# A change to a kernel

A Trainium2 kernel in Tile. Each change is traced through the code before it is run; then its result is given, and at the end why.

## The inputs

From the reference program:

~~~python
D_MODEL = 1024
BATCH = 1
SEQ = 512
DEPTH = 2
N_MIXERS = 2
N_GLA_LAYERS = (DEPTH + 1) // 2
N_SWA_LAYERS = DEPTH // 2
GLA_HEADS = 4
GLA_DK = D_MODEL // 2
GLA_DV = D_MODEL
GLA_HK = GLA_DK // GLA_HEADS
GLA_HV = GLA_DV // GLA_HEADS
GLA_GATE_RANK = 16
GLA_GATE_NORMALIZER = 16.0
GLA_CHUNK = 64
GLA_IN = 2 * GLA_DK + 2 * GLA_DV + GLA_GATE_RANK
SWA_HEAD_DIM = 64
SWA_Q_HEADS = D_MODEL // SWA_HEAD_DIM
SWA_GROUP = 8
SWA_KV_HEADS = SWA_Q_HEADS // SWA_GROUP
SWA_WINDOW = 128
SWA_BLOCK = SWA_WINDOW
SWA_IN = (SWA_Q_HEADS + 2 * SWA_KV_HEADS) * SWA_HEAD_DIM
D_FF = 4 * D_MODEL
NORM_EPS = 1e-6
POOL_WINDOWS = (2, 4, 8, 16)
POOL_GROUP = D_MODEL // 8
POOL_WIDTH = POOL_GROUP * len(POOL_WINDOWS)
SSM_D_INNER = D_MODEL
SSM_HEAD_DIM = 64
SSM_HEADS = SSM_D_INNER // SSM_HEAD_DIM
SSM_GROUPS = 2
SSM_STATE = 128
SSM_CONV = 4
SSM_CHUNK = 128
SSM_CONV_DIM = SSM_D_INNER + 2 * SSM_GROUPS * SSM_STATE
EVEN_IN = POOL_WIDTH + SSM_D_INNER + SSM_CONV_DIM + SSM_HEADS
def setup_inputs(seed=0):
    out = dict(first_inputs(seed))
    for name, value in second_inputs(seed + 1).items():
        if name != "x":
            out[name + "_2"] = value
    return out
def setup_inputs(seed=0):
    import zlib
    import numpy as np
    out = dict(_drawn_inputs(seed))
    spreads = {}
    factors = {'gla_b_gate_up': 8.0,
     'swa_sinks': 7.274,
     'pool_scale_2': 3.714,
     'conv_b_2': 8.0,
     'd_skip_2': 8.0,
     'ssm_norm_w_2': 4.522,
     'q_norm_w_2': 8.0,
     'kv_norm_w_2': 5.023,
     'fgate_b_2': 29.944}
    for name, (base, spread) in spreads.items():
        noise = np.random.default_rng([zlib.crc32(name.encode()), seed]).standard_normal(out[name].shape)
        drawn = base * np.exp(spread * noise) if base else spread * noise
        out[name] = __import__('jax').numpy.asarray(drawn.astype(out[name].dtype))
    for name, factor in factors.items():
        out[name] = (out[name] * factor).astype(out[name].dtype)
    return out
~~~

## The kernel

This version passes the check below. Parts that the changes do not touch are left out, as marked.

~~~python
import numpy as np
import concourse.bass as bass
import concourse.tile as tile
from concourse import mybir
F32 = mybir.dt.float32
BF16 = mybir.dt.bfloat16
F32R = mybir.dt.float32r
U32 = mybir.dt.uint32
AF = mybir.ActivationFunctionType
ALU = mybir.AluOpType
P, T, D, NT = 128, 512, 1024, 4
NEG = -1.0e30
ALPHA = 4.0 ** 0.25
GLA_IN, SWA_IN, EVEN_IN, ODD_IN, DFF, DFF2 = 3088, 1280, 3088, 2344, 4096, 2816
def _consts():
# ... lines 16 to 25 left out
    add = lambda keep: np.where(keep, 0.0, NEG).astype(np.float32)
# ... lines 27 to 140 left out
class Net:
    def __init__(self, tc, I, out, weights, stack):
        self.tc, self.nc, self.I, self.out, self.W = tc, tc.nc, I, out, weights
        pool = lambda name, bufs, **k: stack.enter_context(tc.tile_pool(name=name, bufs=bufs, **k))
        self.pw = pool("w", 1)
        self.ps = pool("ps", 4, space=bass.MemoryType.PSUM)
# ... lines 147 to 156 left out
        self.ident = self.c("ident")
# ... lines 158 to 171 left out
    def bank(self, tag):
        return self.ps.tile([P, 512], F32, tag=tag, name=self.nm("ps" + tag), bufs=4)
    def big(self, dt=F32R):
        return self.pw.tile([P, 8, T], dt, tag="T", name=self.nm("T"), bufs=6)
    def s(self, dt=F32):
        return self.pw.tile([P, 512], dt, tag="s", name=self.nm("s"), bufs=8)
    def w(self, dt=F32):
        return self.pw.tile([P, 512], dt, tag="w", name=self.nm("w"), bufs=12)
    def sm(self, n=16, bufs=12):
        return self.pw.tile([P, 16], F32, tag="sm", name=self.nm("sm"), bufs=bufs)[:, :n]
    def junk(self):
        return self.pw.tile([P, 512], BF16, tag="junk", name=self.nm("junk"), bufs=1)
    def small(self):
        b = self.pw.tile([P, 56], F32, tag="small", name=self.nm("small"), bufs=1)
# ... lines 186 to 188 left out
    def bcast(self, name):
        b = self.pw.tile([P, D], F32, tag="wb", name=self.nm("wb"), bufs=2)
        r = BROWS.index(name)
        self.nc.gpsimd.dma_start(b, self.I["bvec"][r : r + 1, :].to_broadcast([P, D]))
        return b
    def split(self, hi, lo, src, scale=None, bias=None):
        nc = self.nc
        if bias is not None:
            nc.scalar.activation(hi, src, AF.Identity, bias=bias)
            nc.vector.scalar_tensor_tensor(out=lo, in0=src, scalar=bias, in1=hi.bitcast(F32), op0=ALU.add, op1=ALU.subtract)
# ... lines 199 to 201 left out
        else:
            nc.scalar.copy(hi, src)
            nc.vector.tensor_tensor(out=lo, in0=src, in1=hi.bitcast(F32), op=ALU.subtract)
    def mm(self, out, a, b, first, last):
        self.nc.tensor.matmul(out, a, b, start=first, stop=last)
    def mm3(self, out, ah, al, bh, bl, first, last):
        self.mm(out, ah, bh, first, False)
        self.mm(out, ah, bl, False, False)
        self.mm(out, al, bh, False, last)
    def unit(self, stream, parts, l, rows, ku, scale=None):
        nc = self.nc
        off, w = self.W.block(stream, parts, l, rows, ku)
        n = ku * w
        raw = self.pw.tile([P, 1024], F32, tag="raw", name=self.nm("raw"), bufs=2)[:, :n]
        hi = self.pw.tile([P, 1024], F32R, tag="whi", name=self.nm("whi"), bufs=4)[:, :n]
        lo = self.pw.tile([P, 1024], F32R, tag="wlo", name=self.nm("wlo"), bufs=4)[:, :n]
        nc.sync.dma_start(raw, self.I["w_" + stream][off : off + P * n].rearrange("(p c) -> p c", p=P))
        if scale is None:
            self.split(hi, lo, raw)
        else:
            for k in range(ku):
                c = slice(k * w, (k + 1) * w)
                self.split(hi[:, c], lo[:, c], raw[:, c], scale=scale(rows[k * P] // P))
        return hi, lo, w
    def units(self, stream, parts, l, korder, scale=None, rowmap=None):
# ... lines 227 to 230 left out
        for i in range(0, len(korder), ku):
            ks = korder[i : i + ku]
            rows = np.concatenate([np.arange(k * P, (k + 1) * P) for k in ks])
            if rowmap is not None:
                rows = rowmap[rows]
            yield (ks,) + self.unit(stream, parts, l, rows, len(ks), scale)
    def gemm_a(self, stream, l, tiles, xT, evac, scale=None, halves=False, K=8, tag="g"):
# ... lines 238 to 242 left out
        if halves:
            us = list(us)
            xT.trace(2)
            for th in range(2):
                tok = slice(256 * th, 256 * th + 256)
                for i in range(0, N, 2):
                    b = self.bank("ga"[(i // 2) % 2])
                    for j in range(i, min(i + 2, N)):
                        r = b[: ws[j], 256 * (j - i) : 256 * (j - i) + 256]
                        for ks, wh, wl, w in us:
                            for q, k in enumerate(ks):
                                cc = slice(q * w + o[j], q * w + o[j + 1])
                                self.mm3(r, wh[:, cc], wl[:, cc], hi[:, k, tok], lo[:, k, tok], k == 0, k == K - 1)
# ... lines 256 to 259 left out
        bs = [self.bank(tag) for _ in tiles]
        for ks, wh, wl, w in us:
            def one(j, q, k):
                cc = slice(q * w + o[j], q * w + o[j + 1])
# ... lines 264 to 273 left out
    def gemm_b(self, stream, l, parts, xT, evac, scale=None, tokens=False, K=8, tag="g"):
# ... lines 275 to 277 left out
        def one(b, t, q, k, wh, wl, w):
            tok = slice(t * P, t * P + P)
            cc = slice(q * w, q * w + w)
            self.mm(b[:, :w], hi[:, k, tok], wh[:, cc], k == 0, False)
            self.mm(b[:, :w], hi[:, k, tok], wl[:, cc], False, False)
            self.mm(b[:, :w], lo[:, k, tok], wh[:, cc], False, k == K - 1)
        if tokens:
            us = list(us)
            xT.trace(2)
            for t in range(NT):
                b = self.bank("g")
# ... lines 289 to 294 left out
        bs = [self.bank(tag) for _ in range(NT)]
# ... lines 296 to 305 left out
    def out_gemm(self, stream, src, l, K, act, bound, scale=None, rowmap=None, order1=None):
        banks = {}
        for half in range(2):
# ... lines 309 to 311 left out
            bs = [self.bank("ga"[half]) for _ in range(NT)]
# ... lines 313 to 315 left out
            def one(t, k, q, wh, wl, w):
                ah, al = act(k, t)
                cc = slice(q * w, q * w + w)
                self.mm(bs[t], ah, wh[:, cc], k == order[0], False)
                self.mm(bs[t], ah, wl[:, cc], False, False)
                self.mm(bs[t], al, wh[:, cc], False, k == order[-1])
# ... lines 322 to 333 left out
    def units_late(self, stream, parts, l, korder, scale=None, rowmap=None):
        w = sum(len(c) for _, c in parts)
        ku = 1024 // w
        for i in range(0, len(korder), ku):
            ks = korder[i : i + ku]
            rows = np.concatenate([np.arange(k * P, (k + 1) * P) for k in ks])
            mapped = rows if rowmap is None else rowmap[rows]
# ... lines 341 to 347 left out
    def rstd(self, ss, n, eps, cols=1):
        r = self.sm(cols)
        self.nc.gpsimd.tensor_scalar(out=r, in0=ss, scalar1=1.0 / n, scalar2=eps, op0=ALU.mult, op1=ALU.add)
        r2 = self.sm(cols)
        self.nc.gpsimd.tensor_tensor(out=r2, in0=r, in1=self.half[:, :cols], op=ALU.pow)
        return r2
    def sumsq2(self, a, b):
        nc = self.nc
        ss = self.sm(2)
        for i, src in enumerate((a, b)):
            nc.scalar.activation(self.junk(), src, AF.Square, accum_out=ss[:, i : i + 1])
        s1 = self.sm(1)
        nc.gpsimd.tensor_tensor(out=s1, in0=ss[:, 0:1], in1=ss[:, 1:2], op=ALU.add)
        return self.rstd(s1, D, 1e-6)
    def to_xT(self, t, halves, xT):
        nc = self.nc
        hi, lo = xT
        tok = slice(t * P, t * P + P)
        for h in range(2):
            b = self.bank("ga"[h])
            for i in range(4):
                nc.tensor.transpose(b[:, i * P : i * P + P], halves[h][:, i * P : i * P + P], self.ident)
            ks = slice(4 * h, 4 * h + 4)
            self.split(hi[:, ks, tok], lo[:, ks, tok], b.rearrange("p (k c) -> p k c", k=4))
    def pre(self, t, xT, norm):
# ... lines 373 to 375 left out
        if norm:
            r = self.sumsq2(*hs)
            ys = []
            for h in range(2):
                y = self.w()
                nc.vector.tensor_scalar(out=y, in0=hs[h], scalar1=r, scalar2=None, op0=ALU.mult)
                ys.append(y)
            hs = ys
        xT.pend.append(lambda: self.to_xT(t, hs, xT))
    def post_rms(self, t, pa, pb, wb, bo=None):
        nc = self.nc
        hs = [pa, pb]
        if bo is not None:
            for h in range(2):
                f = self.w()
                nc.vector.tensor_tensor(out=f, in0=hs[h], in1=bo[:, 512 * h : 512 * h + 512], op=ALU.add)
                hs[h] = f
        r = self.sumsq2(*hs)
        for h in range(2):
            c = slice(512 * h, 512 * h + 512)
            m = self.w()
            nc.vector.scalar_tensor_tensor(out=m, in0=hs[h], scalar=r, in1=wb[:, c], op0=ALU.mult, op1=ALU.mult)
            nc.vector.tensor_tensor(out=self.x[t][:, c], in0=self.x[t][:, c], in1=m, op=ALU.add)
    def post_ln(self, t, pa, pb, g, b):
        nc = self.nc
        x = self.x[t]
        st = self.sm(12)
        for h, p in enumerate((pa, pb)):
            c = slice(512 * h, 512 * h + 512)
            nc.vector.scalar_tensor_tensor(out=x[:, c], in0=x[:, c], scalar=ALPHA, in1=p, op0=ALU.mult, op1=ALU.add)
            nc.vector.bn_stats(st[:, 6 * h : 6 * h + 6], x[:, c])
        mv = self.sm(2)
        nc.vector.bn_aggr(mv, st.rearrange("p (a b) -> p a b", a=2))
        r = self.rstd(mv[:, 1:2], 1.0, 1e-5)
        nc.vector.scalar_tensor_tensor(out=x, in0=x, scalar=mv[:, 0:1], in1=g, op0=ALU.subtract, op1=ALU.mult)
        nc.vector.scalar_tensor_tensor(out=x, in0=x, scalar=r, in1=b, op0=ALU.mult, op1=ALU.add)
# ... lines 412 to 429 left out
    def start(self, norm):
        xT = self.new_xT()
        for t in range(NT):
            (self.nc.scalar if t % 2 else self.nc.sync).dma_start(self.x[t], self.I["x"][t * P : t * P + P, :])
# ... lines 434 to 436 left out
    def ffn(self, xT, kind, l, post, nxt):
# ... lines 438 to 443 left out
        col = lambda n: np.arange(n * P, n * P + P)
        for g in range(8 if mlp else 11):
            if mlp:
                tiles = [("mlp_w_up", col(4 * g + j)) for j in range(4)]
# ... lines 448 to 451 left out
            else:
                tiles = [(s, col(2 * g + j)) for s in ("ffn_w_gate_2", "ffn_w_up_2") for j in range(2)]
# ... lines 454 to 462 left out
        bs = {(hf, t): self.bank("ga"[hf]) for hf in range(2) for t in range(NT)}
        def one(hf, t, k, ah, al, wh, wl):
            tok = slice(t * P, t * P + P)
            self.mm(bs[hf, t], ah[:, tok], wh, k == 0, False)
            self.mm(bs[hf, t], ah[:, tok], wl, False, False)
            self.mm(bs[hf, t], al[:, tok], wh, False, k == K - 1)
# ... lines 469 to 471 left out
        for i in range(K // 2):
            hl = []
            for k in (2 * i, 2 * i + 1):
                hh, ll = self.w(F32R), self.w(F32R)
                self.split(hh, ll, h(k))
                hl.append((hh, ll))
            rows = np.arange(2 * i * P, 2 * i * P + 2 * P)
            for hf in range(2):
                wh, wl, w = self.unit(stream, [(src, np.arange(512) + 512 * hf)], l, rows, 2)
                for q in range(2):
                    a = (2 * i + q, hl[q][0], hl[q][1], wh[:, q * w : q * w + w], wl[:, q * w : q * w + w])
                    if i >= K // 2 - 2:
                        late.append((hf, a))
# ... lines 485 to 492 left out
    def gla(self, xT, post, nxt):
# ... lines 494 to 498 left out
        nc.gpsimd.dma_start(wraw, self.I["wg3"])
        w3 = self.w(F32R)
        nc.scalar.copy(w3, wraw)
# ... lines 502 to 510 left out
        def ev_glr(j, b, t0, t1):
            nc.scalar.copy(g3[0:16], b)
            nc.scalar.copy(g3[64:80], b)
            nc.vector.tensor_tensor(out=g3[32:48], in0=b, in1=g3[0:16].bitcast(F32), op=ALU.subtract)
        def gates():
            la = []
            for t in range(NT):
                z = self.bank("a")
                self.mm(z, g3[:, t * P : t * P + P], w3, True, True)
                a = self.w()
                nc.scalar.activation(a, z, AF.Abs)
                nc.scalar.activation(a, a, AF.Exp, scale=-1.0)
                nc.scalar.activation(a, a, AF.Ln, bias=one)
                nc.vector.scalar_tensor_tensor(out=a, in0=z, scalar=0.0, in1=a, op0=ALU.min, op1=ALU.subtract)
                la.append(a)
            for h in range(4):
                b = self.bank("a")
                for t in range(NT):
                    self.mm(b[:, t * P : t * P + P], la[t][:, h * P : h * P + P], self.c("tri64"), True, True)
                E[h], Ei[h] = self.s(), self.s()
                nc.scalar.activation(E[h], b, AF.Exp)
                nc.scalar.activation(Ei[h], b, AF.Exp, scale=-1.0)
                dec[h] = self.sm(8)
                nc.gpsimd.tensor_copy(dec[h], E[h].rearrange("p (n c) -> p n c", c=64)[:, :, 63])
        def ev_qk(names):
            def ev(j, b, t0, t1):
                kind, h = names[j]
                if kind == "q":
                    nc.vector.scalar_tensor_tensor(out=E[h], in0=b, scalar=float(128 ** -0.5), in1=E[h], op0=ALU.mult, op1=ALU.mult)
# ... lines 540 to 545 left out
        def v_half(i, tokens=False):
            def ev(t, b):
                nc.scalar.copy(vv[:, t, 512 * i : 512 * i + 512], b)
# ... lines 549 to 553 left out
        def head(h):
            qd, ki = E[h], Ei[h]
            hc = slice(256 * h, 256 * h + 256)
            ke = self.w()
            r64 = lambda a: a.rearrange("p (n c) -> p n c", c=64)
            nc.gpsimd.tensor_tensor(out=r64(ke), in0=r64(ki), in1=dec[h].unsqueeze(2).to_broadcast([P, 8, 64]), op=ALU.mult)
            qz = []
            for c in range(2):
# ... lines 562 to 564 left out
                nc.gpsimd.tensor_copy(v4(z), v4(qd))
                qz.append(z)
            b = self.bank("a")
            for t in range(NT):
                nc.tensor.transpose(b[:, t * P : t * P + P], ke[:, t * P : t * P + P], self.ident)
            keT = self.w()
            nc.scalar.copy(keT, b)
            S = [self.w() for _ in range(4)]
            Sn = lambda n: S[(n - 1) // 2][:, ((n - 1) % 2) * 256 : ((n - 1) % 2) * 256 + 256]
            for n in range(7):
                if n % 2 == 0:
                    b = self.bank("a")
                r = b[:, (n % 2) * 256 : (n % 2) * 256 + 256]
                rows = slice(64 * (n % 2), 64 * (n % 2) + 64)
                self.mm(r, keT[rows, (n // 2) * P : (n // 2) * P + P], vv[rows, n // 2, hc], True, True)
                if n == 0:
                    nc.scalar.copy(Sn(1), r)
                else:
                    nc.vector.scalar_tensor_tensor(out=Sn(n + 1), in0=Sn(n), scalar=dec[h][:, n : n + 1], in1=r, op0=ALU.mult, op1=ALU.add)
            b = self.bank("a")
            for t in range(NT):
                self.mm(b[:, t * P : t * P + P], ki[:, t * P : t * P + P], qd[:, t * P : t * P + P], True, True)
            at = self.w()
            nc.gpsimd.memset(at, 0.0)
            r4 = lambda a: a.rearrange("p (t c) -> p t c", t=NT)
            nc.vector.copy_predicated(r4(at), self.c("tri64").bitcast(U32).unsqueeze(1).to_broadcast([P, NT, P]), r4(b))
            ss = self.sm(4)
            obs = []
            for t in range(NT):
                if t % 2 == 0:
                    ob = self.bank("a")
                    obs.append(ob)
                r = ob[:, (t % 2) * 256 : (t % 2) * 256 + 256]
                tok = slice(t * P, t * P + P)
                self.mm(r, at[:, tok], vv[:, t, hc], True, False)
                if t > 0:
                    self.mm(r, qz[0][:, tok], Sn(2 * t), False, False)
                self.mm(r, qz[1][:, tok], Sn(2 * t + 1), False, True)
                nc.scalar.activation(self.junk()[:, :256], r, AF.Square, accum_out=ss[:, t : t + 1])
            r_ = self.rstd(ss, 256, 1e-6, 4)
            on = []
            for t in range(NT):
                if t % 2 == 0:
                    on.append(self.w())
                c = slice((t % 2) * 256, (t % 2) * 256 + 256)
                nc.vector.scalar_tensor_tensor(out=on[-1][:, c], in0=obs[t // 2][:, c], scalar=r_[:, t : t + 1], in1=gg[:, t, hc], op0=ALU.mult, op1=ALU.mult)
            for j in range(2):
                b = self.bank("a")
                for t in range(NT):
                    c0 = (t % 2) * 256 + j * P
                    nc.tensor.transpose(b[:, t * P : t * P + P], on[t // 2][:, c0 : c0 + P], self.ident)
# ... lines 616 to 632 left out
    def swa(self, xT, post, nxt):
# ... lines 634 to 636 left out
        small = self.small()
        nsink = self.sm()
        nc.vector.tensor_scalar(out=nsink, in0=small[:, 0:16], scalar1=-1.0, scalar2=None, op0=ALU.mult)
# ... lines 640 to 642 left out
        def ev(names):
            def f(j, b, t0, t1):
                n = names[j]
                if n == "k":
                    self.split(kh[:, t0:t1], kl[:, t0:t1], b, bias=self.v("swab", 8))
                elif n == "v":
                    vT = self.w()[:, : t1 - t0]
                    nc.scalar.activation(vT, b, AF.Identity, bias=self.v("swab", 9))
                    p = self.bank("a")[:, : t1 - t0]
                    for c in range(0, t1 - t0, P):
                        nc.tensor.transpose(p[:, c : c + P], vT[:, c : c + P], self.ident)
                    self.split(vh[:, t0:t1], vl[:, t0:t1], p)
                else:
                    self.split(qh[:, n, t0:t1], ql[:, n, t0:t1], b, bias=self.v("swab", n))
            return f
# ... lines 658 to 664 stand in the diff
                p = self.s()
                ps.append(p)
                k0 = max(b - 1, 0) * P
                nk = b * P + P - k0
                for hh in range(2):
                    rows = slice(64 * hh, 64 * hh + 64)
                    r = bk[:, 256 * hh : 256 * hh + nk]
                    pr = p[:, 256 * hh : 256 * hh + nk]
                    qs = slice(b * P, b * P + P)
                    self.mm3(r, qh[rows, j, qs], ql[rows, j, qs], kh[rows, k0 : k0 + nk], kl[rows, k0 : k0 + nk], True, True)
# ... lines 675 to 677 left out
                    nc.vector.tensor_tensor_reduce(out=v(pr), in0=v(r), in1=m, scale=-0.125, scalar=nsink[:, 2 * j + hh : 2 * j + hh + 1],
                                                   op0=ALU.add, op1=ALU.min, accum_out=nm[:, i : i + 1])
                    nc.scalar.activation(pr, pr, AF.Exp, scale=-1.0, bias=nm[:, i : i + 1], accum_out=den[:, i : i + 1])
            es = self.sm(8)
            nc.vector.tensor_tensor(out=es.rearrange("p (b h) -> p b h", h=2), in0=nm.rearrange("p (b h) -> p b h", h=2),
                                    in1=small[:, 2 * j : 2 * j + 2].unsqueeze(1).to_broadcast([P, 4, 2]), op=ALU.add)
            nc.scalar.activation(es, es, AF.Exp)
            nc.vector.tensor_tensor(out=den, in0=den, in1=es, op=ALU.add)
            nc.vector.reciprocal(den, den)
            for b in range(4):
                for hh in range(2):
# ... lines 689 to 694 stand in the diff
                bk = self.bank("a")
                for hh in range(2):
                    c0 = 256 * hh
                    nc.tensor.transpose(bk[:, c0 : c0 + P], ps[kt][:, c0 + (P if kt else 0) : c0 + (P if kt else 0) + P], self.ident)
                    if kt < 3:
                        nc.tensor.transpose(bk[:, c0 + P : c0 + 256], ps[kt + 1][:, c0 : c0 + P], self.ident)
                pth, ptl = self.w(F32R), self.w(F32R)
                v = lambda a: a.rearrange("p (a c) -> p a c", a=2)[:, :, :nq]
                self.split(v(pth), v(ptl), v(bk))
                ks = slice(kt * P, kt * P + P)
                for hh in range(2):
                    r = o[hh][:, kt * P : kt * P + nq]
                    c = slice(256 * hh, 256 * hh + nq)
                    self.mm(r, vh[:, ks], pth[:, c], kt == 0, False)
                    self.mm(r, vh[:, ks], ptl[:, c], False, False)
                    self.mm(r, vl[:, ks], pth[:, c], False, kt == 3)
            for hh in range(2):
# ... lines 712 to 725 stand in the diff
        return xT2
    def even(self, xT, post, nxt):
        nc = self.nc
        src = "even_w_in_2"
        ar = np.arange
        small = self.small()
        tm = lambda a: a.rearrange("p a c -> p (a c)").rearrange("p (t c) -> p t c", t=NT)
        h8 = lambda a: a.rearrange("p (e c) -> p e c", c=64)
        b8 = lambda a: a.unsqueeze(2).to_broadcast([P, 8, 64])
        z, xs, ub = tm(self.big(F32)), None, None
        cst = self.w(F32R)
        identr, evmr, selr = cst[:, 0:128], cst[:, 128:256], cst[:64, 256:272]
        nc.gpsimd.memset(cst.bitcast(F32), 0.0)
        nc.scalar.copy(identr, self.ident)
        nc.scalar.copy(evmr, self.c("evm"))
        nc.scalar.copy(selr, self.c("sel")[:64])
        st = self.w(F32R)
# ... lines 743 to 750 stand in the diff
                nc.scalar.activation(z[:, t, 512 * i : 512 * i + 512], b, AF.Silu)
            self.gemm_b("ev_in", 0, [(src, 512 + 512 * i + ar(512))], xT, ev, tokens=tokens)
        def ev_dt(b):
            d = self.w()
            nc.scalar.activation(d[:16], b, AF.Identity, bias=self.v("dtb", 0)[:16])
            p = self.bank("a")
            for t in range(NT):
                nc.tensor.transpose(p[:, 16 * t : 16 * t + 16], d[:16, t * P : t * P + P], self.ident[:16, :16])
# ... lines 759 to 761 left out
            nc.scalar.activation(u, u, AF.Exp, scale=-1.0)
            V.tensor_scalar(out=s, in0=u, scalar1=2.0, scalar2=None, op0=ALU.add)
# ... lines 764 to 767 left out
            for n in (15, 13, 11, 9, 7, 5, 3):
                V.scalar_tensor_tensor(out=da, in0=da, scalar=1.0 / n, in1=u, op0=ALU.add, op1=ALU.mult)
            V.scalar_tensor_tensor(out=da, in0=da, scalar=1.0, in1=s, op0=ALU.add, op1=ALU.mult)
            V.tensor_scalar(out=u, in0=p[:, :64], scalar1=0.0, scalar2=0.5, op0=ALU.max, op1=ALU.mult)
            V.tensor_tensor(out=dt, in0=da, in1=u, op=ALU.add)
            V.tensor_scalar(out=dt, in0=dt, scalar1=2.0, scalar2=None, op0=ALU.mult)
            al = self.sm()
            nc.scalar.activation(al, small[:, 40:56], AF.Exp)
            r4 = lambda a: a.rearrange("p (t h) -> p t h", t=NT)
            V.scalar_tensor_tensor(out=r4(da), in0=r4(dt), scalar=-1.0, in1=al.unsqueeze(1).to_broadcast([P, NT, 16]), op0=ALU.mult, op1=ALU.mult)
            p = self.bank("a")
            acs, tot = p[:, 0:64], p[:, 64:128]
            self.mm(acs, self.c("tri"), da, True, True)
            self.mm(tot, self.c("ones").to_broadcast([P, P]), da, True, True)
            nc.scalar.activation(eacs, acs, AF.Exp)
            nc.scalar.activation(cd, tot, AF.Exp)
            V.tensor_scalar(out=nacs, in0=acs, scalar1=-1.0, scalar2=None, op0=ALU.mult)
            V.tensor_tensor(out=dst, in0=tot, in1=nacs, op=ALU.add)
            nc.scalar.activation(dst, dst, AF.Exp)
            p = self.bank("a")
            for t in range(NT):
                self.mm(p[:16, t * P : t * P + P], da[:, 16 * t : 16 * t + 16], self.c("tri"), True, True)
            nc.scalar.copy(st[0:16], p[:16])
            nc.vector.tensor_tensor(out=st[32:48], in0=p[:16], in1=st[0:16].bitcast(F32), op=ALU.subtract)
        def conv(n, b, out):
            nc.scalar.activation(out, b, AF.Identity, scale=self.v("convw", 36 + n), bias=self.v("convb", n))
            for i in (1, 2, 3):
                nc.vector.scalar_tensor_tensor(out=out[:, i:], in0=b[:, : T - i], scalar=self.v("convw", 12 * (3 - i) + n), in1=out[:, i:], op0=ALU.mult, op1=ALU.add)
            nc.scalar.activation(out, out, AF.Silu)
        def ev(names):
            def f(j, b, t0, t1):
                nonlocal xs, ub
# ... lines 800 to 802 left out
                elif n[0] == "B":
# ... lines 804 to 806 left out
                    p = self.bank("a")
                    for t in range(NT):
                        nc.tensor.transpose(p[:, t * P : t * P + P], Bm[g][:, t * P : t * P + P], self.ident)
                    Bt[g] = self.s()
                    nc.scalar.copy(Bt[g], p)
                elif n[0] == "C":
                    g = int(n[1])
                    Cm[g] = self.s()
                    conv(10 + g, b, Cm[g])
                    p = self.bank("a")
                    for t in range(NT):
                        c = slice(t * P, t * P + P)
                        self.mm(p[:, c], Bm[g][:, c], Cm[g][:, c], True, True)
                    cbT[g] = self.w()
                    nc.scalar.copy(cbT[g], p)
                elif n[0] == "x":
                    i = int(n[1])
                    if xs is None:
                        xs = tm(self.big(F32))
                    y = self.w()
                    conv(i, b, y)
                    p = self.bank("a")
                    for t in range(NT):
                        nc.tensor.transpose(p[:, t * P : t * P + P], y[:, t * P : t * P + P], self.ident)
                    nc.scalar.copy(xs[:, :, i * P : i * P + P], p.rearrange("p (t c) -> p t c", t=NT))
                else:
                    if ub is None:
                        ub = self.big(F32)
                    nc.scalar.copy(ub[:, int(n[1])], b)
            return f
        def proj(names):
            base = {"u": 0, "x": 1536, "B": 2560, "C": 2816}
# ... lines 839 to 844 stand in the diff
                cur = ub[:, g]
                for i in range(g + 1):
                    sh = 1 << i
                    nx = ub[:, 4 + (i + g) % 4]
                    nc.gpsimd.tensor_tensor(out=nx[:, sh:], in0=cur[:, sh:], in1=cur[:, : T - sh], op=ALU.add)
                    nc.gpsimd.tensor_copy(nx[:, :sh], cur[:, :sh])
                    cur = nx
                nc.vector.tensor_tensor(out=cur[:, :w_], in0=cur[:, :w_], in1=self.c("inv")[:, :w_], op=ALU.mult)
                nc.vector.tensor_scalar(out=cur[:, w_:], in0=cur[:, w_:], scalar1=1.0 / w_, scalar2=None, op0=ALU.mult)
                nc.vector.tensor_tensor(out=cur, in0=cur, in1=ub[:, g], op=ALU.subtract)
                p = self.bank("a")
# ... lines 856 to 928 stand in the diff
            tok = slice(t * P, t * P + P)
            return (yp[:, k, tok], yp[:, 4 + k, tok]) if k < 4 else (yT[0][:, k - 4, tok], yT[1][:, k - 4, tok])
        self.out_gemm("ev_out", "even_w_out_2", 0, 12, act, bound, scale=lambda k: self.v("evout", k), order1=list(range(4, 12)) + list(range(4)))
        return xT2
    def odd(self, xT, post, nxt):
        nc = self.nc
        src = "odd_w_in_2"
        ar = np.arange
        small = self.small()
        cst = self.w(F32R)
        selr, NF = cst[:, 0:16], self.w(F32R)
        nc.scalar.copy(selr, self.c("sel"))
# ... lines 941 to 947 left out
        def rope(a, tmp, t, n):
            a4 = a.rearrange("p n (two c) -> p n two c", two=2)
            t4 = tmp.rearrange("p (n two c) -> p n two c", n=n, two=2)
            b = lambda v: v.unsqueeze(1).unsqueeze(1).to_broadcast([P, n, 2, 16])
# ... lines 952 to 954 left out
            nc.vector.tensor_tensor(out=a4[:, :, 1], in0=a4[:, :, 1], in1=t4[:, :, 0], op=ALU.add)
        def ev_c(t, b):
            tok = slice(t * P, t * P + P)
            nc.vector.tensor_tensor(out=lf[:, 8 * t : 8 * t + 8], in0=b[:, 288:296], in1=small[:, 32:40], op=ALU.add)
            nc.scalar.copy(kr[:, t], b[:, 256:288])
            rope(kr[:, t : t + 1], sc[:, 192 + 32 * t : 224 + 32 * t], t, 1)
            ss = self.sm(1)
            nc.scalar.activation(self.junk()[:, :256], b[:, :256], AF.Square, accum_out=ss)
            r = self.rstd(ss, 256, 1e-6)
            c = self.w()
            nc.vector.tensor_scalar(out=c[:, :256], in0=b[:, :256], scalar1=r, scalar2=None, op0=ALU.mult)
            p = self.bank("a")
            for k in range(2):
                nc.tensor.transpose(p[:, k * P : k * P + P], c[:, k * P : k * P + P], self.ident)
            for k in range(2):
                self.split(ck[k][:, tok], ck[2 + k][:, tok], p[:, k * P : k * P + P])
        def fgate():
            nc.scalar.activation(lt, lf, AF.Abs)
            nc.scalar.activation(lt, lt, AF.Exp, scale=-1.0)
            nc.scalar.activation(lt, lt, AF.Ln, bias=self.c("ones"))
            nc.vector.scalar_tensor_tensor(out=lf, in0=lf, scalar=0.0, in1=lt, op0=ALU.min, op1=ALU.subtract)
            p = self.bank("a")
            for t in range(NT):
                for u in range(t + 1):
                    rhs = self.c("tri") if u == t else self.c("ones").to_broadcast([P, P])
                    self.mm(p[:8, t * P : t * P + P], lf[:, 8 * u : 8 * u + 8], rhs, u == 0, u == t)
# ... lines 981 to 986 stand in the diff
                n = b * P + P
                bk = self.bank("a")[:, :n]
                if decay is not None:
                    rr = slice(row, row + 64)
                    self.mm(bk, selr[rr, decay : decay + 1].to_broadcast([64, P]), NF[rr, :n], True, False)
                self.mm3(bk, *q(b), *k(n), decay is None, True)
                p = self.s()[:, :n]
                ps.append(p)
                nc.vector.tensor_tensor_reduce(out=p, in0=bk, in1=self.cam(n), scale=-scale, scalar=3.0e38, op0=ALU.add, op1=ALU.min,
                                               accum_out=nm[:, b : b + 1])
                nc.scalar.activation(p, p, AF.Exp, scale=-1.0, bias=nm[:, b : b + 1], accum_out=den[:, b : b + 1])
# ... lines 998 to 1003 stand in the diff
                n = T - kt * P
                bk = self.bank("a")[:, :n]
                for b in range(kt, NT):
                    nc.tensor.transpose(bk[:, (b - kt) * P : (b - kt) * P + P], ps[b][:, kt * P : kt * P + P], self.ident)
                ph, pl = self.w(F32R)[:, :n], self.w(F32R)[:, :n]
                self.split(ph, pl, bk)
                vh, vl = v(kt)
                self.mm3(o[:m, kt * P :], vh, vl, ph, pl, kt == 0, kt == NT - 1)
            self.split(out[0], out[1], o[row : row + 64])
        fq = fk = fv = None
# ... lines 1014 to 1019 left out
        fq, fk, fv = self.big(), self.big(), self.big()
        for kind, base in (("q", 0), ("k", 512)):
            self.gemm_a("od_in", 0, [(src, base + P * i + ar(P)) for i in range(4)], xT,
                        lambda j, b, t0, t1, kind=kind: ev_fox((kind, j), b, t0, t1))
        self.gemm_b("od_in", 0, [(src, 1024 + ar(512))], xT, lambda t, b: self.split(fv[:, t], fv[:, 4 + t], b))
        oF = self.big()
        for h in range(8):
            r = 64 * (h % 2)
            rows, i = slice(r, r + 64), h // 2
            vc = slice(64 * h, 64 * h + 64) if r == 0 else slice(P * i, P * i + P)
# ... lines 1030 to 1035 stand in the diff
            nc.scalar.activation(self.junk(), b, AF.Square, accum_out=ss)
            r = self.rstd(ss, 512, 1e-6)
            c = self.w()
            nc.vector.tensor_scalar(out=c, in0=b, scalar1=r, scalar2=None, op0=ALU.mult)
            cqs.append(c)
        self.gemm_b("od_in", 0, [(src, 1544 + ar(512))], xT, ev_cq)
        cq = self.big()
        for t in range(NT):
            p = self.bank("g")
            for k in range(4):
                nc.tensor.transpose(p[:, k * P : k * P + P], cqs[t][:, k * P : k * P + P], self.ident)
            tok = slice(t * P, t * P + P)
            self.split(cq[:, 0:4, tok], cq[:, 4:8, tok], p.rearrange("p (k c) -> p k c", k=4))
        mv = self.big()
        oM = self.big()
# ... lines 1051 to 1053 left out
        for gr in range(2):
            q_, k_ = self.big(), self.big()
            def heads_T(dst, y, t):
                p = self.bank("g")
                for i in range(4):
                    nc.tensor.transpose(p[:96, i * P : i * P + P], y[:, 96 * i : 96 * i + 96], self.ident)
                tok = slice(t * P, t * P + P)
                self.split(dst[:96, 0:4, tok], dst[:96, 4:8, tok], p[:96].rearrange("p (k c) -> p k c", k=4))
            def ev_k(t, b):
                y = self.w()
                y3 = y[:, :384].rearrange("p (n c) -> p n c", n=4)
                nc.scalar.copy(y3[:, :, :64], b.rearrange("p (n c) -> p n c", n=4))
                nc.scalar.copy(y3[:, :, 64:], kr[:, t].unsqueeze(1).to_broadcast([P, 4, 32]))
                heads_T(k_, y, t)
            def ev_q(t, b):
                y = self.w()
                nc.scalar.copy(y[:, :384], b)
# ... lines 1071 to 1074 left out
            self.gemm_b("uq", 0, [("w_uq_2", 384 * gr + ar(384))], cqT, ev_q, scale=qn, K=4)
            if gr == 0:
                vcols = np.concatenate([128 * h + 64 + ar(64) for h in range(8)])
                self.gemm_b("ukv", 0, [("w_ukv_2", vcols)], ckT(2), lambda t, b: self.split(mv[:, t], mv[:, 4 + t], b), scale=kvn, K=2)
            for i in range(4):
                h = 4 * gr + i
                r = 64 * (h % 2)
                rows, j = slice(r, r + 64), h // 2
                vc = slice(64 * h, 64 * h + 64) if r == 0 else slice(P * j, P * j + P)
# ... lines 1084 to 1089 stand in the diff
            o = oF if k < 4 else oM
            return o[:, k % 4, tok], o[:, 4 + k % 4, tok]
        self.out_gemm("od_out", "odd_w_out_2", 0, 8, act, bound, order1=[6, 7, 0, 1, 2, 3, 4, 5])
        return xT2
def _arrays(x):
    x = {k: np.asarray(v) for k, v in x.items()}
    return {"x": np.ascontiguousarray(x["x"].reshape(T, D)), "consts": CONSTS, "cvec": _cvec(x), "bvec": _bvec(x),
            "wg3": _wg3(x), "poolw": np.ascontiguousarray(x["pool_w_2"][0].transpose(1, 0, 2).reshape(P, 512))}, x
# ... lines 1098 to 1103 left out
def _program(net, parts):
    xT = net.start(parts[0] in ("gla", "mlp0", "swa", "mlp1"))
    L = {"gla": lambda xT, n: net.gla(xT, ("rms", "mixpost0"), n),
# ... lines 1107 to 1113 left out
    for i, p in enumerate(parts):
        n = "end" if i + 1 == len(parts) else "norm" if parts[i + 1] in ("mlp0", "swa", "mlp1") else "plain"
        xT = L[p](xT, n)
ALL = ["gla", "mlp0", "swa", "mlp1", "even", "ffn0", "odd", "ffn1"]
def kernel(**inputs):
# ... lines 1119 to 1123 left out
    I = {}
    for k, a in arrays.items():
        I[k] = nc.dram_tensor("in_" + k, a.shape, mybir.dt.from_np(a.dtype), kind="ExternalInput").ap()
    for st in STREAMS:
        I["w_" + st] = nc.dram_tensor("in_w_" + st, (_wsize(st),), F32, kind="ExternalInput").ap()
    out = nc.dram_tensor("out", (T, D), F32, kind="ExternalOutput").ap()
    weights = Weights()
    with tile.TileContext(nc) as tc, ExitStack() as stack:
        _program(Net(tc, I, out, weights, stack), ALL)
# ... lines 1133 to 1136 left out
~~~

## The check

Each version is built for the chip and then run in the instruction-level simulator with its race detector on. The run must end, and the outputs must be finite and agree with the reference within bounds. A version can fail by a data race, a semaphore race, a deadlock, NaN or inf, wrong values, a read of memory that it has not written, or a refusal by the build. The simulator fills memory that was never written with NaN and refuses most reads of bytes that still belong to an earlier tile. Tile gives a tile its slot at its first write; tiles of one tag take their slots in the order in which the code first writes them, while other ready work may be reordered; a deadlock over slots is found when the kernel is built. The race detector takes semaphore waits and drains, with what follows from them, as order. Queue order serves between TensorE's matmuls and transposes, except in the row-tile case below; on another engine it does not order a compute instruction's write after an earlier compute instruction's read, whatever the distance. It also counts as data races, when nothing orders them, two engines on one PSUM bank and 32-partition quadrant, reads included; two matmuls from different row tiles of one tiling mode into one bank and quadrant; and two Pool instructions in which different Q7 cores both read or both write the same 16 partitions, the cores being counted from each operand's start partition. A wait on an engine's compute instruction covers its earlier compute instructions. Most reads of SBUF or PSUM bytes last written under another tensor's name are refused, padding included.

## Change 1, to the kernel above

~~~diff
--- before.py
+++ after.py
@@ -658,7 +658,8 @@
         def proj(names, halves=False):
             cols = lambda n: SWA_K if n == "k" else SWA_V if n == "v" else SWA_Q[n]
             self.gemm_a("swa_in", 0, [(src, cols(n)) for n in names], xT, ev(names), scale, halves=halves)
-        def pair(j):
+        done = {}
+        def scores(j):
             ps, nm, den = [], self.sm(8), self.sm(8)
             for b in range(4):
                 bk = self.bank("a")
@@ -689,6 +690,9 @@
                     i = 2 * b + hh
                     pr = ps[b][:, 256 * hh : 256 * hh + (256 if b else P)]
                     nc.vector.tensor_scalar(out=pr, in0=pr, scalar1=den[:, i : i + 1], scalar2=None, op0=ALU.mult)
+            done[j] = ps
+        def values(j):
+            ps = done.pop(j)
             o = [self.bank("a") for _ in range(2)]
             for kt in (0, 2, 1, 3):
                 nq = 256 if kt < 3 else P
@@ -712,14 +716,19 @@
                 rows = slice(64 * hh, 64 * hh + 64)
                 self.split(oT[0][rows, j], oT[1][rows, j], o[hh][rows])
         proj(["k", "v", 0, 1], halves=True)
-        pair(0)
-        pair(1)
+        scores(0)
+        scores(1)
+        values(0)
         proj([2, 3, 4, 5])
         for j in range(2, 6):
-            pair(j)
+            scores(j)
+            values(j - 1)
         proj([6, 7])
-        pair(6)
-        pair(7)
+        scores(6)
+        values(5)
+        scores(7)
+        values(6)
+        values(7)
         bound, xT2 = self.bounder(post, nxt)
         act = lambda k, t: (oT[0][:, k, t * P : t * P + P], oT[1][:, k, t * P : t * P + P])
         self.out_gemm("swa_out", "swa_w_out", 0, 8, act, bound, rowmap=SWA_ROWS, order1=[7, 6, 0, 1, 2, 3, 4, 5])
@@ -743,8 +752,6 @@
         nc.gpsimd.memset(st.bitcast(F32), 0.0)
         sc = self.w()
         dt, da, nacs, eacs, dst, cd, t0_, t1_ = [sc[:, 64 * i : 64 * i + 64] for i in range(8)]
-        pw = self.w()
-        nc.gpsimd.dma_start(pw, self.I["poolw"])
         Bm, Cm, Bt, cbT, prev = {}, {}, {}, {}, {}
         def z_half(i, tokens=False):
             def ev(t, b):
@@ -839,6 +846,8 @@
             cols = lambda n: 3072 + ar(16) if n == "dt" else base[n[0]] + P * int(n[1]) + ar(P)
             self.gemm_a("ev_in", 0, [(src, cols(n)) for n in names], xT, ev(names))
         def pools():
+            pw = self.w()
+            nc.gpsimd.dma_start(pw, self.I["poolw"])
             yp = self.big()
             for g in range(4):
                 w_ = 2 << g
@@ -856,73 +865,93 @@
                 self.mm(p, pw[:, g * P : g * P + P], cur, True, True)
                 self.split(yp[:, g], yp[:, 4 + g], p)
             return yp
-        def chunk(t):
+        quads, ssq = {}, {}
+        def decays(t, g):
             tok = slice(t * P, t * P + P)
-            ss = self.sm(2)
-            ys = []
-            for g in range(2):
-                gc = slice(512 * g, 512 * g + 512)
-                col = lambda a: a[:, 16 * t + 8 * g : 16 * t + 8 * g + 8]
-                xdt, dx, xd = self.w(), self.w(), self.w()
-                nc.vector.tensor_tensor(out=h8(xdt), in0=h8(xs[:, t, gc]), in1=b8(col(dt)), op=ALU.mult)
-                nc.gpsimd.tensor_tensor(out=h8(xd), in0=h8(xs[:, t, gc]), in1=b8(small[:, 16 + 8 * g : 24 + 8 * g]), op=ALU.mult)
-                if t < NT - 1:
-                    nc.gpsimd.tensor_tensor(out=h8(dx), in0=h8(xdt), in1=b8(col(dst)), op=ALU.mult)
-                yb = self.bank("a")
-                for qd in range(2):
-                    b = self.bank("a")
-                    r4 = lambda a: a.rearrange("p (e c) -> p e c", e=4)
-                    self.mm(r4(b), identr, evmr.unsqueeze(1).to_broadcast([P, 4, P]), True, False)
-                    for e in range(4):
-                        hd = 8 * g + 4 * qd + e
-                        self.mm(b[:, e * P : e * P + P], selr[:, hd : hd + 1].to_broadcast([64, P]), st[:64, tok], False, e == 3)
-                    L = self.w()
-                    for e in range(4):
-                        i = 16 * t + 8 * g + 4 * qd + e
-                        nc.scalar.activation(L[:, e * P : e * P + P], b[:, e * P : e * P + P], AF.Exp, bias=nacs[:, i : i + 1])
-                    nc.vector.tensor_tensor(out=r4(L), in0=r4(L), in1=cbT[g][:, tok].unsqueeze(1).to_broadcast([P, 4, P]), op=ALU.mult)
-                    for e in range(4):
-                        c = slice(64 * (4 * qd + e), 64 * (4 * qd + e) + 64)
-                        self.mm(yb[:, c], L[:, e * P : e * P + P], xdt[:, c], True, True)
-                y = self.w()
-                if t > 0:
-                    yo = self.bank("a")
-                    self.mm(yo, Cm[g][:, tok], prev[g], True, True)
-                    nc.vector.tensor_tensor(out=h8(y), in0=h8(yo), in1=b8(col(eacs)), op=ALU.mult)
-                    nc.gpsimd.tensor_tensor(out=xd, in0=xd, in1=y, op=ALU.add)
-                if t < NT - 1:
-                    sb = self.bank("a")
-                    self.mm(sb, Bt[g][:, tok], dx, True, True)
-                    if t == 0:
-                        prev[g] = self.s()
-                        nc.scalar.copy(prev[g], sb)
-                    else:
-                        nc.vector.tensor_tensor(out=h8(prev[g]), in0=h8(prev[g]), in1=b8(col(cd)), op=ALU.mult)
-                        nc.vector.tensor_tensor(out=prev[g], in0=prev[g], in1=sb, op=ALU.add)
-                nc.vector.tensor_tensor(out=y, in0=yb, in1=xd, op=ALU.add)
-                nc.vector.tensor_tensor(out=y, in0=y, in1=z[:, t, gc], op=ALU.mult)
-                nc.scalar.activation(self.junk(), y, AF.Square, accum_out=ss[:, g : g + 1])
-                ys.append(y)
+            gc = slice(512 * g, 512 * g + 512)
+            col = lambda a: a[:, 16 * t + 8 * g : 16 * t + 8 * g + 8]
+            r4 = lambda a: a.rearrange("p (e c) -> p e c", e=4)
+            Ls = []
+            for qd in range(2):
+                b = self.bank("a")
+                self.mm(r4(b), identr, evmr.unsqueeze(1).to_broadcast([P, 4, P]), True, False)
+                for e in range(4):
+                    hd = 8 * g + 4 * qd + e
+                    self.mm(b[:, e * P : e * P + P], selr[:, hd : hd + 1].to_broadcast([64, P]), st[:64, tok], False, e == 3)
+                L = self.w()
+                for e in range(4):
+                    i = 16 * t + 8 * g + 4 * qd + e
+                    nc.scalar.activation(L[:, e * P : e * P + P], b[:, e * P : e * P + P], AF.Exp, bias=nacs[:, i : i + 1])
+                nc.vector.tensor_tensor(out=r4(L), in0=r4(L), in1=cbT[g][:, tok].unsqueeze(1).to_broadcast([P, 4, P]), op=ALU.mult)
+                Ls.append(L)
+            xdt, dx = self.w(), None
+            nc.vector.tensor_tensor(out=h8(xdt), in0=h8(xs[:, t, gc]), in1=b8(col(dt)), op=ALU.mult)
+            if t < NT - 1:
+                dx = self.w()
+                nc.gpsimd.tensor_tensor(out=h8(dx), in0=h8(xdt), in1=b8(col(dst)), op=ALU.mult)
+            nc.gpsimd.tensor_tensor(out=h8(xs[:, t, gc]), in0=h8(xs[:, t, gc]), in1=b8(small[:, 16 + 8 * g : 24 + 8 * g]), op=ALU.mult)
+            quads[t, g] = Ls, xdt, dx
+        def chunk(t, g):
+            tok = slice(t * P, t * P + P)
+            gc = slice(512 * g, 512 * g + 512)
+            col = lambda a: a[:, 16 * t + 8 * g : 16 * t + 8 * g + 8]
+            Ls, xdt, dx = quads.pop((t, g))
+            xd, y = xs[:, t, gc], z[:, t, gc]
+            if t > 0:
+                yo = self.bank("a")
+                self.mm(yo, Cm[g][:, tok], prev[g], True, True)
+                tmp = self.w()
+                nc.vector.tensor_tensor(out=h8(tmp), in0=h8(yo), in1=b8(col(eacs)), op=ALU.mult)
+                nc.gpsimd.tensor_tensor(out=xd, in0=xd, in1=tmp, op=ALU.add)
+            if t < NT - 1:
+                sb = self.bank("a")
+                self.mm(sb, Bt[g][:, tok], dx, True, True)
+                if t == 0:
+                    prev[g] = self.s()
+                    nc.scalar.copy(prev[g], sb)
+                else:
+                    nc.vector.tensor_tensor(out=h8(prev[g]), in0=h8(prev[g]), in1=b8(col(cd)), op=ALU.mult)
+                    nc.vector.tensor_tensor(out=prev[g], in0=prev[g], in1=sb, op=ALU.add)
+            yb = self.bank("a")
+            for e in range(8):
+                c = slice(64 * e, 64 * e + 64)
+                self.mm(yb[:, c], Ls[e // 4][:, (e % 4) * P : (e % 4) * P + P], xdt[:, c], True, True)
+            nc.vector.tensor_tensor(out=xd, in0=yb, in1=xd, op=ALU.add)
+            nc.vector.tensor_tensor(out=y, in0=xd, in1=y, op=ALU.mult)
+            if g == 0:
+                ssq[t] = self.sm(2)
+            nc.scalar.activation(self.junk(), y, AF.Square, accum_out=ssq[t][:, g : g + 1])
+        def normed(t):
+            tok = slice(t * P, t * P + P)
             s1 = self.sm(1)
-            nc.gpsimd.tensor_tensor(out=s1, in0=ss[:, 0:1], in1=ss[:, 1:2], op=ALU.add)
+            nc.gpsimd.tensor_tensor(out=s1, in0=ssq[t][:, 0:1], in1=ssq[t][:, 1:2], op=ALU.add)
             r = self.rstd(s1, 1024, 1e-6)
             for g in range(2):
-                nc.vector.tensor_scalar(out=ys[g], in0=ys[g], scalar1=r, scalar2=None, op0=ALU.mult)
+                y = z[:, t, 512 * g : 512 * g + 512]
+                nc.vector.tensor_scalar(out=y, in0=y, scalar1=r, scalar2=None, op0=ALU.mult)
                 b = self.bank("a")
                 for i in range(4):
-                    nc.tensor.transpose(b[:, i * P : i * P + P], ys[g][:, i * P : i * P + P], self.ident)
+                    nc.tensor.transpose(b[:, i * P : i * P + P], y[:, i * P : i * P + P], self.ident)
                 ks = slice(4 * g, 4 * g + 4)
                 self.split(yT[0][:, ks, tok], yT[1][:, ks, tok], b.rearrange("p (k c) -> p k c", k=4))
+        def ssm(g):
+            decays(0, g)
+            for t in range(NT):
+                if t + 1 < NT:
+                    decays(t + 1, g)
+                chunk(t, g)
         z_half(0, tokens=True)
         proj(["dt", "B0", "B1"])
-        proj(["u0", "u1", "u2", "u3"])
         proj(["C0", "C1", "x0", "x1"])
-        proj(["x2", "x3", "x4", "x5"])
-        proj(["x6", "x7"])
+        proj(["x2", "x3", "u0", "u1"])
+        ssm(0)
+        proj(["x4", "x5", "x6", "x7"])
         z_half(1)
+        ssm(1)
+        proj(["u2", "u3"])
         yT = self.new_xT()
         for t in range(NT):
-            chunk(t)
+            normed(t)
         yp = pools()
         bound, xT2 = self.bounder(post, nxt)
         def act(k, t):
@@ -981,6 +1010,7 @@
             for r in (0, 64):
                 nc.scalar.activation(NF[r : r + 8], p[:8], AF.Copy, scale=-8.0)
                 nc.vector.scalar_tensor_tensor(out=NF[r + 32 : r + 40], in0=p[:8], scalar=-8.0, in1=NF[0:8].bitcast(F32), op0=ALU.mult, op1=ALU.subtract)
+        wait = []
         def head(q, k, v, scale, out, row, decay=None):
             ps, nm, den = [], self.sm(4), self.sm(4)
             for b in range(NT):
@@ -998,6 +1028,10 @@
             nc.vector.reciprocal(den, den)
             for b in range(NT):
                 nc.vector.tensor_scalar(out=ps[b], in0=ps[b], scalar1=den[:, b : b + 1], scalar2=None, op0=ALU.mult)
+            wait.append(lambda: values(ps, v, out, row))
+            if len(wait) > 1:
+                wait.pop(0)()
+        def values(ps, v, out, row):
             o = self.bank("a")
             m = 64 if row == 0 else P
             for kt in range(NT):
@@ -1030,6 +1064,7 @@
             head(lambda b: (fq[rows, i, b * P : b * P + P], fq[rows, 4 + i, b * P : b * P + P]),
                  lambda n: (fk[rows, i, :n], fk[rows, 4 + i, :n]),
                  lambda t: (fv[:, t, vc], fv[:, 4 + t, vc]), 0.125, (oF[rows, i], oF[rows, 4 + i]), r, decay=h)
+        wait.pop(0)()
         cqs = []
         def ev_cq(t, b):
             ss = self.sm(1)
@@ -1084,6 +1119,7 @@
                 head(lambda b: (q_[:96, i, b * P : b * P + P], q_[:96, 4 + i, b * P : b * P + P]),
                      lambda n: (k_[:96, i, :n], k_[:96, 4 + i, :n]),
                      lambda t: (mv[:, t, vc], mv[:, 4 + t, vc]), float(96 ** -0.5), (oM[rows, j], oM[rows, 4 + j]), r)
+        wait.pop(0)()
         bound, xT2 = self.bounder(post, nxt)
         def act(k, t):
             tok = slice(t * P, t * P + P)
~~~

### Trace

1. Hunks in order.
- swa: `pair(j)` splits into `scores(j)` and `values(j)`, passing `ps` through `done`. Tags `s`, `a`, `w`.
- swa call order: `values` lags `scores` by one pair.
- even: `pw` moves from the prologue into `pools()`. Tag `w`.
- even: `chunk(t)` becomes `decays(t, g)`, `chunk(t, g)`, `normed(t)` and `ssm(g)`. `xs` and `z` are updated in place, and `ssq[t]` is kept in `sm`. The `proj` groups are reordered.
- odd: `head` pushes `lambda: values(ps, v, out, row)` onto `wait`, popped one head later. A flush `wait.pop(0)()` follows each head loop. Tags `s`, `a`, `w`.

2. swa slots. Does `s` (8 bufs) hold the lagged `ps`? `scores(0)` and `scores(1)` take 4 each, so 8. `values(0)` last reads the first four before `scores(2)` first writes its own. In the middle, `scores(3)` runs after `values(1)` has been coded, with `ps` of 2 live, so 8 again. At the end, `scores(7)` follows `values(5)`, so 8. The lines that allocate `kh`, `kl`, `vh` and `vl` are left out, so the whole sum for `s` cannot be formed. The printed lines stay within 8.

3. swa data. `done.pop(j)` returns the list that the same `j` stored, and `oT[0][rows, j]` uses the parameter. `qh[:, n]` for n = 2..5 is projected before `scores(2)`, and 6, 7 before `scores(6)`. `vh` and `vl` come with the first projection. Each read follows its writer in code, so Tile's dependencies order it.

4. even, tag `w` with 12 bufs. Persistent tiles are `cst`, `st`, `sc` and two `cbT`, 5 in all. `decays(0)` adds two `L`, `xdt` and `dx`, giving 9. `decays(1)` before `chunk(0)` asks for four more, giving 13. Is that a deadlock? The thirteenth, `dx` of t = 1, waits for a slot. `chunk(0)` first writes no `w` tile; its `sb` matmul reads `dx` of t = 0 and frees it. That work is ready and may be reordered ahead.
At t = 1, `dx` of t = 2 waits likewise, and `tmp` stands behind it. The `sb` matmul on `dx` of t = 1 does not need `tmp`, so it frees one slot; `yb` then frees `L`, `L` and `xdt`, which serves `tmp`. The banks `yo`, `sb`, `yb` are three of four `a` slots, and the `b` banks of `decays` are free after their Exp reads. At t = 3 there is no `dx`. The cycle does not close.

5. even, values in place. `xdt` reads `xs[:, t, gc]` before the Pool multiplication by `small[:, 16 + 8 * g : ...]` overwrites it, and Tile records that write after read. Afterwards `xd` gains `yo * eacs` and then `yb`, which is the old sum. `y` becomes `xd * z`. `yo` reads `prev[g]` before its update. `Bt`, `Cm`, `Bm` and `prev` make 8 `s` tiles, as many as the tag holds.

6. even, projections. `ssm(0)` needs columns 0..511 of `xs`, that is x0..x3, written by the third and fourth `proj`. `ssm(1)` needs x4..x7 and `z_half(1)`, both before it. `u2` and `u3` come before `pools`. Column widths still sum to 272 + 512 + 512 + 512 + 256. Tag `T`: `xT` (2), `z`, `xs` and `ub` make 5; the last `proj` releases `xT` before both `yT` tiles are needed. `ssq` holds four of 12 `sm`. No Pool operand is in PSUM: `yo` goes through Vector into `tmp`. This part closes.

7. odd, what the deferred call captures. `ps`, `v`, `out` and `row` are parameters of one call to `head`, so those names stay fixed. `out` is the tuple `(oF[rows, i], oF[rows, 4 + i])`, evaluated at the call. `v` is itself a function: `lambda t: (fv[:, t, vc], fv[:, 4 + t, vc])`. Its `vc` is a variable of `odd`, not bound as a default. When is it read? Only at `vh, vl = v(kt)` in `values`, which now runs inside the next call to `head`.

8. Run it. At h = 0, r = 0 and `vc = slice(0, 64)`; `wait` has length 1, so nothing runs. At h = 1, r = 64 and `vc = slice(P * 0, P * 0 + P)`, columns 0..127. `head` appends, the length is 2, and `wait.pop(0)()` runs `values` of head 0 with `row` = 0. There `m = 64`, but `v(0)` now gives `fv[:, 0, 0:128]`, 128 columns. The call is `self.mm3(o[:64, 0:], vh, vl, ph, pl, True, False)`: output 64 partitions by 512, stationary operand 128 by 128, moving operand 128 by 512.

9. Can that matmul be legal? The Trainium skill's TensorE page gives a matmul as `lhsT.T @ rhs`, so 128 stationary columns produce 128 output rows. The destination names 64. The operands contradict each other.
At h = 2 the opposite occurs: `values` of head 1 has `row` = 64 and `m = P`, while `vc = slice(128, 192)` gives 64 columns for a 128-partition output. The same mismatch recurs at every deferred head until the flush. For the flush after h = 7, `vc` is still that of head 7, so that one call is right.

10. The second head loop has the same shape: `lambda t: (mv[:, t, vc], mv[:, 4 + t, vc])` with `vc` rebound for each `i`. Its `q` and `k` lambdas are consumed at once in the score loop and are unaffected. Had the sizes agreed, the values would belong to the neighbouring head.

11. odd, slots. Two heads' `ps` make 8 `s` tiles when `head(h + 1)` finishes its scores; the allocation of `ck` is left out, so that total cannot be formed. It would be met only after tracing, later than step 8.

12. Weighing. The swa and even changes close on printed lines. The late-bound `vc` is certain on every schedule and arises while instructions are created, before any slot or simulator check. A 64-partition output with a 128-column stationary operand should be refused as the kernel is built; were it let through, the attention output would be wrong. The forecast is a build refusal at the first deferred `values` of the odd layer.

Verdict before the run: the build refuses it (chance of passing: 3 in 100).

### Result

The version was refused by the build.

~~~text
AssertionError: matmul output partition dimension mismatch: expected 128 (lhsT free dimension), but got 64
  line 1031, in <lambda>: wait.append(lambda: values(ps, v, out, row))
  line 1045, in values: self.mm3(o[:m, kt * P :], vh, vl, ph, pl, kt == 0, kt == NT - 1)
  line 208, in mm3: self.mm(out, ah, bh, first, False)
  line 206, in mm: self.nc.tensor.matmul(out, a, b, start=first, stop=last)
~~~

## Trying a fix

Steps 7 to 9 found this fault: at h = 1 the deferred `v(0)` reads the rebound `vc`, so `lhsT` has 128 columns while head 0's `m` makes the output 64 partitions. A repair must fix `vc` per head, in the `mv` loop of step 10 too.

~~~diff
--- before.py
+++ after.py
@@ -1064,5 +1064,5 @@
             head(lambda b: (fq[rows, i, b * P : b * P + P], fq[rows, 4 + i, b * P : b * P + P]),
                  lambda n: (fk[rows, i, :n], fk[rows, 4 + i, :n]),
-                 lambda t: (fv[:, t, vc], fv[:, 4 + t, vc]), 0.125, (oF[rows, i], oF[rows, 4 + i]), r, decay=h)
+                 lambda t, vc=vc: (fv[:, t, vc], fv[:, 4 + t, vc]), 0.125, (oF[rows, i], oF[rows, 4 + i]), r, decay=h)
         wait.pop(0)()
         cqs = []
@@ -1119,5 +1119,5 @@
                 head(lambda b: (q_[:96, i, b * P : b * P + P], q_[:96, 4 + i, b * P : b * P + P]),
                      lambda n: (k_[:96, i, :n], k_[:96, 4 + i, :n]),
-                     lambda t: (mv[:, t, vc], mv[:, 4 + t, vc]), float(96 ** -0.5), (oM[rows, j], oM[rows, 4 + j]), r)
+                     lambda t, vc=vc: (mv[:, t, vc], mv[:, 4 + t, vc]), float(96 ** -0.5), (oM[rows, j], oM[rows, 4 + j]), r)
         wait.pop(0)()
         bound, xT2 = self.bounder(post, nxt)
~~~

Each lambda now keeps its own head's `vc`, so 64 columns meet `m = 64` and 128 meet `m = P`, also across `gr`. No tile is added. The refusal came during tracing and may hide a slot deadlock: two heads' `ps` fill all 8 `s` slots, and the allocations of `ck` and of `kh`, `kl`, `vh`, `vl` are not printed. The printed counts for even fit, so a pass is the likelier result. Chance of passing: 75 in 100.

The patched version passed the check.

The passing run confirms that binding `vc=vc` cures the fault, with all of the change's deferrals kept and no order added. The slot deadlock that the forecast feared does not occur. The `mv` edit was not run alone: the failing run stopped in the `fv` loop, so its need is read from the code. No further printed place calls for it. The patched version was not run on a chip.

## Why change 1 failed

The rule is Python's: a lambda looks a free variable up when it is called, not when it is made. Before the change `v(kt)` ran inside the same `head` call, before the loop could rebind `vc`; that timing alone protected these lines. The shape rule, that stationary columns become output partitions, comes from `lhsT.T @ rhs` on the TensorE page of the Trainium skill.

On a chip. The build refuses this version, so no program exists and nothing reaches a chip.

The trace in hindsight. The forecast was right. Steps 7 to 9 decided it, and step 10 found the second lambda; the patched version binds both.

Step 10's remark that, had the sizes agreed, "the values would belong to the neighbouring head" holds only if each slice covers one head. As coded, a head with r = 64 has `slice(P * j, P * j + P)`, which spans both heads of the pair, so at h = 1 columns 0 to 127 contain head 0's own 0 to 63.

Step 6 is false where it says that x0..x3 are "written by the third and fourth `proj`". They are written by the second, `proj(["C0", "C1", "x0", "x1"])`, counting from `proj(["dt", "B0", "B1"])`, and the third, `proj(["x2", "x3", "u0", "u1"])`. Both still precede `ssm(0)`, so its conclusion stands.

Step 7 is false where it calls `ps` a parameter of `head`. It is a local list made inside each call. It is not rebound after the lambda is made, so the conclusion that these names stay fixed stands.

Steps 2 and 11 leave the `s` totals open because of left-out allocations, and step 6's `T` count leans on left-out code too. The patched version keeps these changes and passes, so those slot doubts and step 4's are settled for this check.

To carry over. When a change stores a callback that used to run at once, list each free variable of the lambda and of the lambdas it holds, and check whether any code rebinds it before the callback runs.
